# Start step of the fp16 token-weight preparation in the hand-written step plan of a fused MLA and pooling block

A Trainium2 kernel in Tile, reviewed for correctness before it was run.

## The reference

~~~python
import jax, jax.numpy as jnp
from jax import lax
import numpy as np
D_MODEL = 1024
BATCH = 1
SEQ = 2048
DEPTH = 1
GRID_W = 64
CTX_LEN = 256
D_MIX = D_MODEL
D_ATTN = D_MIX // 2
D_POOL = D_MIX - D_ATTN
MLA_HEADS = 4
QK_NOPE_DIM = 128
QK_ROPE_DIM = 64
QK_HEAD_DIM = QK_NOPE_DIM + QK_ROPE_DIM
V_HEAD_DIM = D_ATTN // MLA_HEADS
Q_LORA_RANK = 256
KV_LORA_RANK = 128
ROPE_AXIS_DIM = QK_ROPE_DIM // 2
ROPE_BASE = 10000.0
POOL_WINDOWS = (2, 4, 8, 16)
POOL_GROUPS = len(POOL_WINDOWS)
POOL_GROUP_DIM = D_POOL // POOL_GROUPS
Q_BLOCK = 128
NORM_EPS = 1e-6
OFF_CQ = 0
OFF_CKV = OFF_CQ + Q_LORA_RANK
OFF_KR = OFF_CKV + KV_LORA_RANK
OFF_GA = OFF_KR + QK_ROPE_DIM
OFF_PIN = OFF_GA + D_ATTN
OFF_GP = OFF_PIN + D_POOL
D_IN_PROJ = OFF_GP + D_POOL
kernel_name = "hymba_mla_pool_adaln_prefix"
def _rms(x, g):
    xf = x.astype(jnp.float32)
    y = xf * lax.rsqrt(jnp.mean(xf * xf, axis=-1, keepdims=True) + NORM_EPS)
    return (y * g.astype(jnp.float32)).astype(x.dtype)
def _rotate_half(x):
    x1, x2 = jnp.split(x, 2, axis=-1)
    return jnp.concatenate([-x2, x1], axis=-1)
def _axial_rope_tables(L):
    rows = L // GRID_W
    row = jnp.repeat(jnp.arange(rows, dtype=jnp.float32), GRID_W)
    col = jnp.tile(jnp.arange(GRID_W, dtype=jnp.float32), rows)
    n_freq = ROPE_AXIS_DIM // 2
    inv = ROPE_BASE ** (-jnp.arange(n_freq, dtype=jnp.float32) / n_freq)
    ang_r = row[:, None] * inv
    ang_c = col[:, None] * inv
    ang = jnp.concatenate([ang_r, ang_r, ang_c, ang_c], axis=-1)
    return jnp.cos(ang), jnp.sin(ang)
def _apply_axial_rope(x, cos, sin):
    xr, xc = jnp.split(x, 2, axis=-1)
    rot = jnp.concatenate([_rotate_half(xr), _rotate_half(xc)], axis=-1)
    c = cos[:, None, :]
    s = sin[:, None, :]
    return (x.astype(jnp.float32) * c + rot.astype(jnp.float32) * s).astype(x.dtype)
def _mla_qkv(u, q_lora_g, w_uq, kv_lora_g, w_ukv, q_norm_g, k_norm_g, rope):
    B, L = u.shape[0], u.shape[1]
    cq = u[..., OFF_CQ:OFF_CKV]
    ckv = u[..., OFF_CKV:OFF_KR]
    k_rope = u[..., OFF_KR:OFF_GA]
    q = (_rms(cq, q_lora_g) @ w_uq).reshape(B, L, MLA_HEADS, QK_HEAD_DIM)
    kv = (_rms(ckv, kv_lora_g) @ w_ukv).reshape(B, L, MLA_HEADS, QK_NOPE_DIM + V_HEAD_DIM)
    k_nope, v = kv[..., :QK_NOPE_DIM], kv[..., QK_NOPE_DIM:]
    k = jnp.concatenate(
        [k_nope, jnp.broadcast_to(k_rope[:, :, None, :], (B, L, MLA_HEADS, QK_ROPE_DIM))], axis=-1)
    q = _rms(q, q_norm_g)
    k = _rms(k, k_norm_g)
    if rope is not None:
        cos, sin = rope
        q = jnp.concatenate([q[..., :QK_NOPE_DIM], _apply_axial_rope(q[..., QK_NOPE_DIM:], cos, sin)], axis=-1)
        k = jnp.concatenate([k[..., :QK_NOPE_DIM], _apply_axial_rope(k[..., QK_NOPE_DIM:], cos, sin)], axis=-1)
    tr = lambda t: jnp.transpose(t, (0, 2, 1, 3))
    return tr(q), tr(k), tr(v)
def _attend(q, k, v):
    B, H, Lq, dk = q.shape
    nb = Lq // Q_BLOCK
    scale = QK_HEAD_DIM ** -0.5
    qb = jnp.transpose(q.reshape(B, H, nb, Q_BLOCK, dk), (2, 0, 1, 3, 4))
    def one(qblk):
        s = jnp.einsum('bhqd,bhkd->bhqk', qblk, k).astype(jnp.float32) * scale
        p = jax.nn.softmax(s, axis=-1)
        return jnp.einsum('bhqk,bhkd->bhqd', p.astype(v.dtype), v)
    o = lax.map(one, qb)
    o = jnp.transpose(o, (1, 3, 0, 2, 4)).reshape(B, Lq, H * v.shape[-1])
    return o
def _multiscale_pool(u, w_pool, pool_scale):
    B, L, _ = u.shape
    ug = u.reshape(B, L, POOL_GROUPS, POOL_GROUP_DIM)
    cs = jnp.concatenate(
        [jnp.zeros((B, 1, POOL_GROUPS, POOL_GROUP_DIM), jnp.float32),
         jnp.cumsum(ug.astype(jnp.float32), axis=1)], axis=1)
    t = jnp.arange(L, dtype=jnp.int32)[:, None]
    w = jnp.array(POOL_WINDOWS, dtype=jnp.int32)[None, :]
    lo = jnp.clip(t - w // 2, 0, L)
    hi = jnp.clip(t - w // 2 + w, 0, L)
    g = jnp.arange(POOL_GROUPS, dtype=jnp.int32)[None, :]
    win_sum = cs[:, hi, g, :] - cs[:, lo, g, :]
    cnt = (hi - lo).astype(jnp.float32)[None, :, :, None]
    pooled = (win_sum / cnt - ug.astype(jnp.float32)).astype(u.dtype)
    y = jnp.einsum('blgc,gcd->blgd', pooled, w_pool).reshape(B, L, D_POOL)
    return y * pool_scale
def _branches(u, mla_out, w_pool, pool_scale):
    gate_a = u[..., OFF_GA:OFF_PIN]
    pool_in = u[..., OFF_PIN:OFF_GP]
    gate_p = u[..., OFF_GP:D_IN_PROJ]
    br_a = jax.nn.silu(gate_a) * mla_out
    br_p = jax.nn.silu(gate_p) * _multiscale_pool(pool_in, w_pool, pool_scale)
    return jnp.concatenate([br_a, br_p], axis=-1)
def setup_inputs(seed: int = 0) -> dict:
    key = jax.random.key(seed)
    ks = jax.random.split(key, 20)
    f32 = jnp.float32
    nrm = lambda k, shape, s: jax.random.normal(k, shape, f32) * s
    return {
        "x": nrm(ks[0], (BATCH, SEQ, D_MODEL), 1.0),
        "c": nrm(ks[1], (BATCH, D_MODEL), 1.0),
        "ctx": nrm(ks[2], (BATCH, CTX_LEN, D_MODEL), 1.0),
        "c_ctx": nrm(ks[3], (D_MODEL,), 1.0),
        "w_mod": nrm(ks[4], (DEPTH, D_MODEL, 3 * D_MODEL), 0.5 * D_MODEL ** -0.5),
        "b_mod": nrm(ks[5], (DEPTH, 3 * D_MODEL), 0.02),
        "norm_g": 1.0 + nrm(ks[6], (DEPTH, D_MODEL), 0.1),
        "w_in": nrm(ks[7], (DEPTH, D_MODEL, D_IN_PROJ), D_MODEL ** -0.5),
        "q_lora_g": 1.0 + nrm(ks[8], (DEPTH, Q_LORA_RANK), 0.1),
        "w_uq": nrm(ks[9], (DEPTH, Q_LORA_RANK, MLA_HEADS * QK_HEAD_DIM), Q_LORA_RANK ** -0.5),
        "kv_lora_g": 1.0 + nrm(ks[10], (DEPTH, KV_LORA_RANK), 0.1),
        "w_ukv": nrm(ks[11], (DEPTH, KV_LORA_RANK, MLA_HEADS * (QK_NOPE_DIM + V_HEAD_DIM)), KV_LORA_RANK ** -0.5),
        "q_norm_g": 1.0 + nrm(ks[12], (DEPTH, QK_HEAD_DIM), 0.1),
        "k_norm_g": 1.0 + nrm(ks[13], (DEPTH, QK_HEAD_DIM), 0.1),
        "w_pool": nrm(ks[14], (DEPTH, POOL_GROUPS, POOL_GROUP_DIM, POOL_GROUP_DIM), POOL_GROUP_DIM ** -0.5),
        "pool_scale": 1.0 + nrm(ks[15], (DEPTH, D_POOL), 0.1),
        "w_out": nrm(ks[16], (DEPTH, D_MIX, D_MODEL), D_MIX ** -0.5),
    }
def reference(x, c, ctx, c_ctx, w_mod, b_mod, norm_g, w_in, q_lora_g, w_uq, kv_lora_g, w_ukv,
              q_norm_g, k_norm_g, w_pool, pool_scale, w_out):
    L = x.shape[1]
    rope = _axial_rope_tables(L)
    for l in range(DEPTH):
        mod = jax.nn.silu(c) @ w_mod[l] + b_mod[l]
        shift, scale, gate = jnp.split(mod, 3, axis=-1)
        mod_c = jax.nn.silu(c_ctx) @ w_mod[l] + b_mod[l]
        shift_c, scale_c, gate_c = jnp.split(mod_c, 3, axis=-1)
        h = _rms(x, norm_g[l]) * (1.0 + scale[:, None, :]) + shift[:, None, :]
        hc = _rms(ctx, norm_g[l]) * (1.0 + scale_c) + shift_c
        u = h @ w_in[l]
        uc = hc @ w_in[l]
        q, k, v = _mla_qkv(u, q_lora_g[l], w_uq[l], kv_lora_g[l], w_ukv[l],
                           q_norm_g[l], k_norm_g[l], rope)
        qc, kc, vc = _mla_qkv(uc, q_lora_g[l], w_uq[l], kv_lora_g[l], w_ukv[l],
                              q_norm_g[l], k_norm_g[l], None)
        k_all = jnp.concatenate([kc, k], axis=2)
        v_all = jnp.concatenate([vc, v], axis=2)
        attn = _attend(q, k_all, v_all)
        y = _branches(u, attn, w_pool[l], pool_scale[l]) @ w_out[l]
        x_new = x + gate[:, None, :] * y
        if l < DEPTH - 1:
            attn_c = _attend(qc, kc, vc)
            yc = _branches(uc, attn_c, w_pool[l], pool_scale[l]) @ w_out[l]
            ctx = ctx + gate_c * yc
        x = x_new
    return x
_drawn_inputs = setup_inputs
def setup_inputs(seed=0):
    import zlib
    import numpy as np
    out = dict(_drawn_inputs(seed))
    spreads = {}
    factors = {'ctx': 8.0,
     'c_ctx': 8.0,
     'b_mod': 5.518,
     'norm_g': 2.944,
     'q_lora_g': 8.0,
     'w_uq': 4.885,
     'kv_lora_g': 8.0,
     'q_norm_g': 8.0,
     'k_norm_g': 8.0,
     'pool_scale': 4.402}
    for name, (base, spread) in spreads.items():
        noise = np.random.default_rng([zlib.crc32(name.encode()), seed]).standard_normal(out[name].shape)
        drawn = base * np.exp(spread * noise) if base else spread * noise
        out[name] = __import__('jax').numpy.asarray(drawn.astype(out[name].dtype))
    for name, factor in factors.items():
        out[name] = (out[name] * factor).astype(out[name].dtype)
    return out
~~~

## The kernel before

This version read memory that it had not written, or went out of bounds:

~~~text
RuntimeError: Attempt to read data for sbuf tensor W330_1716 (id: 285) accessed memory that's potentially conflicting with
  - W34_206 (line 72, id: 52)
~~~

Parts that the change does not touch are left out, as marked.

~~~python
from contextlib import ExitStack
import concourse.bass as bass
import concourse.tile as tile
from concourse import mybir
from concourse.masks import make_identity
from concourse._compat import with_exitstack
F32 = mybir.dt.float32
F32R = mybir.dt.float32r
F16 = mybir.dt.float16
AF = mybir.ActivationFunctionType
ALU = mybir.AluOpType
AX = mybir.AxisListType
S, L, D = 2048, 256, 1024
KT = D // 128
H = 4
DN, DR, DV = 128, 64, 128
DQK = DN + DR
QR = 256
NTOK = 448
HB = 256
NKEY = L + S
NJ = NKEY // 128
EPS = 1e-6
SCALE = DQK ** -0.5
KW = 1536
QKG, VG, PG = 2.0 ** 11, 2.0 ** 12, 15.0
LN2 = 0.6931471805599453
BUFS = {"W": 5, "B": 8, "M": 6, "T": 10, "U": 5}
STARTUP = "X0 N0 L0 K0 X1 A0 N1 B0 L1 C0 A1 D0 L2 E0 B1 K1 L3 G0 A2 E1 G1 C1 D1 B2 C2 A3 B3 E2 K2 F0 G2 R0 C3 K3 D2 E3 R1 R2 D3 G3 R3"
KPS = (8, 4, 0, 3)
LO_POOL = ((1, 0), (1, 1))
WLO_POOL = (0, 3)
TOK_ORDER = [(hf, k) for hf in (0, 1, "c", 2, 3, 4, 5, 6, 7) for k in range(2)]
TOK_STEPS = (0, 1, 5, 9, 14, 18, 27, 29, 30, 42, 48, 52, 55, 58, 63, 69, 72, 76)
AT = (0, 0, 2, 4, 6)
X_AT = {0: "c", 11: 2}
PROD_AT = {"c": (6, 3), 2: (16, 1), 4: (35, 3), 6: (54, 1)}
GATE_AT = (25, 3)
TW_AT = (12, 2)
KV_AT = 79
Q_AT = 87
ATT_AT = 88
ATT_N = 2
ATT_MAX = 18
LAG = 28
LAG_END, LAG_LAST = 28, 22
K_PF = (3, 5)
WO_AT = (1, 4, 7, 10, 13, 15, 17, 18)
BR_AT = 16
CHUNKS = ((0, 512), (512, 512), (1024, 512), (1536, 512), (2048, 256))
G_A, G_PIN, G_P = 448, 960, 1472
@with_exitstack
def tile_hybrid_block(ctx: ExitStack, tc: tile.TileContext, x, c, cx, c_ctx, w_mod, b_mod, norm_g,
                      w_in, q_lora_g, w_uq, kv_lora_g, w_ukv, q_norm_g, k_norm_g, w_pool,
                      pool_scale, w_out, rope_t, edge_t, out):
    nc = tc.nc
    x, cx, out = x[0], cx[0], out[0]
    w_mod, w_in, w_uq, w_ukv, w_pool, w_out = (w[0] for w in (w_mod, w_in, w_uq, w_ukv, w_pool, w_out))
    b_mod, norm_g, q_lora_g, kv_lora_g = b_mod[0], norm_g[0], q_lora_g[0], kv_lora_g[0]
    q_norm_g, k_norm_g, pool_scale, c = q_norm_g[0], k_norm_g[0], pool_scale[0], c[0]
    cst = ctx.enter_context(tc.tile_pool(name="cst", bufs=1))
    sb = ctx.enter_context(tc.tile_pool(name="sb", bufs=1))
    sm = ctx.enter_context(tc.tile_pool(name="sm", bufs=3))
    ps = ctx.enter_context(tc.tile_pool(name="ps", bufs=1, space=bass.MemoryType.PSUM))
    dr = ctx.enter_context(tc.tile_pool(name="dr", bufs=1, space=bass.MemoryType.DRAM))
    PBUFS = {"A": 5, "X": 2, "O": 1}
    uid = [0]
    def nm(s):
        uid[0] += 1
        return f"{s}{uid[0]}"
    def st(tag, shape, dt=F32):
        return sb.tile([128] + list(shape), dt, tag=tag, bufs=BUFS[tag], name=nm(tag))
    def pt(tag, shape=(512,), dt=F32):
        return ps.tile([128, *shape], dt, tag=tag, bufs=PBUFS[tag], name=nm("p" + tag))
    def small(n, tag):
        return sm.tile([128, n], F32, tag=tag, name=nm(tag))
    def split(src, hi, lo, eng=None):
        a = nc.scalar.activation(out=hi, in_=src, func=AF.Copy)
        (eng or nc.vector).tensor_tensor(out=lo, in0=src, in1=hi if hi.dtype == F16 else hi.bitcast(F32),
                                         op=ALU.subtract)
        return a.ins
    def rsqrt_mean(ssq, n, k, tag, gain=1.0):
        t = small(k, tag + "m")
        nc.vector.tensor_scalar(out=t, in0=ssq, scalar1=1.0 / (n * gain * gain), scalar2=EPS / (gain * gain),
                                op0=ALU.mult, op1=ALU.add)
        r = small(k, tag + "r")
        nc.gpsimd.tensor_tensor(out=r, in0=t, in1=nhalf[:, :k], op=ALU.pow)
        return r
    kd = dr.tile([H, 128, 3, NKEY], F16, name="kd")
    vd = dr.tile([128, NJ, 2, 128], F16, name="vd")
    qd = dr.tile([128, H * 4, 512, 2], F16, name="qd")
    qrd = dr.tile([128, 2 * 4, 512, 2], F16, name="qrd")
    gad = dr.tile([H, 128, S], F32, name="gad")
    brd = dr.tile([2, H, 128, S], F32, name="brd")
    gated = dr.tile([D], F32, name="gated")
    rvd = dr.tile([16, 512], F32, name="rvd")
    wd = dr.tile([12, 128, 2, KT, 128], F16, name="wd")
    ident = cst.tile([128, 128], F32, name="ident")
    make_identity(nc, ident)
    ident16 = cst.tile([128, 128], F16, name="ident16")
    nc.vector.tensor_copy(out=ident16, in_=ident)
    nhalf = cst.tile([128, 8], F32, name="nhalf")
    nc.vector.memset(nhalf, -0.5)
    junk = cst.tile([128, D], mybir.dt.bfloat16, name="junk")
    ones = cst.tile([128, 1], F32, name="ones")
    nc.vector.memset(ones, 1.0)
    ones2 = cst.tile([128, 128], F32, name="ones2")
    nc.vector.memset(ones2, 1.0)
    ssw = cst.tile([128, 20], F32, name="ssw")
    scl = cst.tile([128, 16], F32, name="scl")
    unscl = cst.tile([128, 14], F32, name="unscl")
    acs, shs = cst.tile([128, KT, 2], F32, name="acs"), cst.tile([128, KT, 2], F32, name="shs")
    queue = []
    def order(a, b, why):
        tc.add_manual_dep(b, a.name, mybir.DependencyInfo(mybir.DependencyClass.NoSync, mybir.DependencyReason.DATA),
                          reason=why)
    def load(out, in_):
        d = nc.sync.dma_start(out=out, in_=in_)
        if queue:
            if queue[-1] is not None:
                order(queue[-1], d.ins, "order of the first loads")
            queue.append(d.ins)
    queue.append(None)
    def to_cols(vecs, name):
        rows = st("T", [128])
        n = 0
        for v in vecs:
            k = v.shape[0] // 128
            load(out=rows[n:n + k, :], in_=v.rearrange("(a b) -> a b", b=128))
            n += k
        p = pt("X")
        nc.tensor.transpose(p[:, :n], rows[0:n, :], ident[0:n, 0:n])
        col = cst.tile([128, n], F32, name=name)
        nc.vector.tensor_copy(out=col, in_=p[:, :n])
        return col
    ccol = to_cols((c, c_ctx), "ccol")
    sc = cst.tile([128, 16], F32, name="sc")
    nc.scalar.activation(out=sc, in_=ccol, func=AF.Silu)
    half_src = {"c": (cx, 0)}
    for i in range(8):
        half_src[i] = (x, i * HB)
    xt = {}
    def load_x(hf):
        src, t0 = half_src[hf]
        t = st("B", [2, D])
        xt[hf] = t
        for k in range(2):
            load(out=t[:, k], in_=src[t0 + k * 128:t0 + (k + 1) * 128, :])
            ssq = small(1, "xs")
            nc.scalar.activation(out=junk, in_=t[:, k], func=AF.Square, accum_out=ssq)
            r = rsqrt_mean(ssq, D, 1, "x")
            nc.vector.tensor_scalar(out=t[:, k], in0=t[:, k], scalar1=r, scalar2=None, op0=ALU.mult)
    FORDER = [(f, g) for g in range(H) for f in (G_PIN, G_P, G_A)]
    wq = []
    wraw16 = {}
    def load_w(n):
        if n >= 12:
            w = st("M", [2, KT, 128], F16)
            load(out=w, in_=wd[n % 12])
            wq.append(w)
            return
        f, g = FORDER[n % 12]
        raw = st("M", [KT, 128])
        load(out=raw, in_=w_in[:, f + g * 128:f + (g + 1) * 128].rearrange("(k p) n -> p k n", p=128))
        w = st("B", [2, KT, 128], F32R)
        split(raw, w[:, 0], w[:, 1])
        wraw16[n] = raw
        wq.append(w)
    def scale_of(c, cols, bound=1.0):
        p = pt("X")
        nc.tensor.matmul(p[:, 0:cols.stop - cols.start], lhsT=ones2, rhs=ssw[:, cols], start=True, stop=True)
        t = small(1, "sca")
        nc.vector.reduce_sum(t, p[:, 0:cols.stop - cols.start], axis=AX.X)
        nc.vector.tensor_scalar(out=t, in0=t, scalar1=bound * 2.0 ** -30, scalar2=1e-30, op0=ALU.mult, op1=ALU.add)
        nc.gpsimd.tensor_tensor(out=scl[:, c:c + 1], in0=t, in1=nhalf[:, 0:1], op=ALU.pow)
    def unscale(c, a, b):
        nc.vector.tensor_tensor(out=unscl[:, c:c + 1], in0=scl[:, a:a + 1], in1=scl[:, b:b + 1], op=ALU.mult)
        nc.vector.reciprocal(out=unscl[:, c:c + 1], in_=unscl[:, c:c + 1])
    def split16(src, hi, lo, scale):
        nc.scalar.activation(out=hi, in_=src, func=AF.Copy, scale=scale)
        nc.vector.scalar_tensor_tensor(out=lo, in0=src, scalar=scale, in1=hi, op0=ALU.mult, op1=ALU.subtract)
    def square(src, c, scale=1.0):
        n = 1
        for k in src.shape[1:]:
            n *= k
        o = junk[:, 0:n]
        if len(src.shape) == 3:
            o = o.rearrange("p (a b) -> p a b", a=src.shape[1])
        nc.scalar.activation(out=o, in_=src, func=AF.Square, scale=scale, accum_out=ssw[:, c:c + 1])
    def store_w16(n):
        raw = wraw16.pop(n)
        square(raw, n)
        yield
        scale_of(n, slice(n, n + 1))
        unscale(n, n, 13)
        w = st("M", [2, KT, 128], F16)
        split16(raw, w[:, 0], w[:, 1], scl[:, n:n + 1])
        nc.sync.dma_start(out=wd[n], in_=w)
    def mod_scale(si):
        for i, v in enumerate((ac, shc)):
            square(v[:, :, si], 16 + 2 * si + i, (32.0, 1.0)[i])
        scale_of(13 + si, slice(16 + 2 * si, 18 + 2 * si), 2.0)
        for o, v in ((acs, ac), (shs, shc)):
            nc.vector.tensor_scalar(out=o[:, :, si], in0=v[:, :, si], scalar1=scl[:, 13 + si:14 + si], scalar2=None,
                                    op0=ALU.mult)
    wt16 = []
    def tok_weights():
        scale_of(12, slice(12, 16))
        for si in range(2):
            unscale(12 + si, 12, 13 + si)
        w = st("W", [2, KT, NTOK], F16)
        wt16.append(w)
        for kk in range(4):
            yield
            raw = st("M", [2, NTOK])
            load(out=raw, in_=w_in[kk * 256:(kk + 1) * 256, 0:NTOK].rearrange("(k p) n -> p k n", p=128))
            k = slice(2 * kk, 2 * kk + 2)
            split16(raw, w[:, 0, k], w[:, 1, k], scl[:, 12:13])
    wth = [st("B", [2304], F32R) for _ in range(2)]
    wtl = st("W", [4608], F32R)
    wtok = [[w[:, 0:1792].rearrange("p (k n) -> p k n", k=4) for w in wth],
            [wtl[:, i * 1792:(i + 1) * 1792].rearrange("p (k n) -> p k n", k=4) for i in range(2)]]
    uk = [wth[0][:, 1792:2304], wtl[:, 3584:4096]]
    def load_wtok(kk):
        raw = st("M", [2, NTOK])
        load(out=raw, in_=w_in[kk * 256:(kk + 1) * 256, 0:NTOK].rearrange("(k p) n -> p k n", p=128))
        k0 = kk % 2 * 2
        split(raw, wtok[0][kk // 2][:, k0:k0 + 2, :], wtok[1][kk // 2][:, k0:k0 + 2, :],
              nc.gpsimd if kk in WLO_POOL else None)
        square(raw, 12 + kk)
    scv = sc.rearrange("p (s k) -> p k s", k=KT)
    modc = cst.tile([128, 4, 4, 2], F32, name="modc")
    ac, shc = cst.tile([128, KT, 2], F32, name="ac"), cst.tile([128, KT, 2], F32, name="shc")
    accx = [st("M", [2, 512]) for _ in range(2)]
    hT = {}
    for hf in range(2):
        hw = st("W", [2, KT, HB], F32R)
        hT[hf] = (hw[:, 0], hw[:, 1])
    def produce(t, hf, k2):
# ... lines 240 to 385 left out
    edge = cst.tile([128, 4, 16], F32, name="edge")
    nc.sync.dma_start(out=edge, in_=edge_t.partition_broadcast(128))
    gr = cst.tile([128, 2, 2, DR], F32, name="gr")
# ... lines 389 to 401 left out
    gmx = cst.tile([128, 2, 4], F32, name="gmx")
    nc.vector.tensor_reduce(out=gmx, in_=gpm.rearrange("p s (a b) -> p s a b", a=4), op=ALU.max, axis=AX.X)
    gm = cst.tile([128, 8], F32, name="gm")
# ... lines 405 to 415 left out
    gqk = cst.tile([128, 1], F32, name="gqk")
# ... lines 417 to 428 left out
    def tok(hf, k):
# ... lines 430 to 457 left out
        kr = sm.tile([128, DR], F32, tag="krp", bufs=2, name=nm("kr"))
        if is_c:
            nc.gpsimd.tensor_tensor(out=kr, in0=u[:, 384:448], in1=kg, op=ALU.mult)
        else:
            rq = rsqrt_mean(ssq[:, 0:1], QR, 1, "cq")
            nc.vector.tensor_scalar(out=u[:, 0:256], in0=u[:, 0:256], scalar1=rq, scalar2=None, op0=ALU.mult)
            kr2 = sm.tile([128, DR], F32, tag="krq", bufs=2, name=nm("kr2"))
# ... lines 465 to 563 left out
    pinc = cst.tile([128, H, 16], F32, name="pinc")
    nc.vector.memset(pinc, 0.0)
    gpc = cst.tile([128, H, 8], F32, name="gpc")
# ... lines 567 to 694 left out
    for i in range(5):
        plan.setdefault(TW_AT[0] + TW_AT[1] * i, []).append(g)
    g = gate_row()
    for i in range(10):
# ... lines 699 to 727 left out
    NP = 2 * len(blocks)
    TP, RS = {}, {}
# ... lines 730 to 791 left out
    O = {}
# ... lines 793 to 841 left out
    def norm(n):
# ... lines 843 to 849 left out
        rr = sm.tile([4, 128], F32, tag="rr", bufs=2, name=nm("rr"))
# ... lines 851 to 939 left out
    PER = 10
    WO_PF = {26: (0, 0), 27: (0, 1), 28: (1, 0), 29: (1, 1)}
# ... lines 942 to 966 left out
    FORM = ((1, "A00", "B00"), (6, "S2", "T2"), (5, "S1", "T1"), (7, "S3", "T3"), (2, "A01", "B10"),
# ... lines 968 to 1115 left out
_INS = ['x', 'c', 'ctx', 'c_ctx', 'w_mod', 'b_mod', 'norm_g', 'w_in', 'q_lora_g', 'w_uq', 'kv_lora_g',
        'w_ukv', 'q_norm_g', 'k_norm_g', 'w_pool', 'pool_scale', 'w_out']
_TABS = ('rope_t', 'edge_t')
def _shape_tables():
    import numpy as np
    row = np.repeat(np.arange(S // 64, dtype=np.float32), 64)
    colp = np.tile(np.arange(64, dtype=np.float32), S // 64)
# ... lines 1123 to 1136 left out
def kernel(**inputs):
# ... lines 1138 to 1146 left out
    for name, a in vals:
        arrays[f"in_{name}_dram"] = a
        args.append(nc.dram_tensor(f"in_{name}_dram", a.shape, _mybir.dt.from_np(a.dtype), kind="ExternalInput").ap())
    args.append(nc.dram_tensor("out_0_dram", (1, S, D), F32, kind="ExternalOutput").ap())
# ... lines 1151 to 1155 left out
~~~

## The change

The kernel interleaves its projection steps with side jobs placed by step number. One job, `tok_weights`, scales the first 448 columns of `w_in`, splits them into fp16 high and low halves, and keeps them in one `W` tile for the token projections after the first two half-blocks. The change starts this job at step 5 instead of step 12, still one piece every two steps. The whole tile is then written before the context tokens, which are projected at steps 14 and 18, read it.

~~~diff
--- before.py
+++ after.py
@@ -35,9 +35,9 @@
 AT = (0, 0, 2, 4, 6)
 X_AT = {0: "c", 11: 2}
 PROD_AT = {"c": (6, 3), 2: (16, 1), 4: (35, 3), 6: (54, 1)}
 GATE_AT = (25, 3)
-TW_AT = (12, 2)
+TW_AT = (5, 2)
 KV_AT = 79
 Q_AT = 87
 ATT_AT = 88
 ATT_N = 2
~~~

## The check

The check is the build for the chip, then a run in the instruction-level simulator with its race detector on. The run must end, and the outputs must be finite and agree with the reference within bounds. The ways it can end:

A. it passes
B. a data race: two accesses to the same memory (SBUF, PSUM or DRAM) that nothing orders, a PSUM bank conflict among them
C. a semaphore race: a wait that different increments can meet, or an increment or clear that is not ordered with a wait and can change what the wait sees
D. deadlock or hang: instructions wait on each other for ever, whether the build finds the cycle, the simulator stops, or the run times out
E. NaN or inf turns up in an output or on the way
F. wrong values: finite, but they differ from the reference by more than the check allows
G. a read of memory that was never written or still holds another tile's data, or an access out of bounds
H. the build refuses the kernel: no space, an operand or instruction that the hardware rules do not allow, or a check of the builder such as low-precision accumulation
I. the chip stops the program with an error

## The review, before the run

**What the old message points at.** `W330` was read where the bytes still belonged to `W34`, a tile from the start-up phase. `tok_weights` allocates `w = st("W", [2, KT, NTOK], F16)` and fills two of the eight k-slices per piece. It yields before each piece, so five calls are needed: one for scales and allocation, four for data. The plan loop `for i in range(5)` supplies exactly five.

**Old trip.** The calls fall at steps 12, 14, 16, 18 and 20. `TOK_ORDER` puts `"c"` third, and `TOK_STEPS` gives it steps 14 and 18. `unscale(12 + si, 12, 13 + si)` for both streams indicates that the context uses this fp16 tile. At step 14 at most k-slices 0 and 1 were written, so a full contraction reads stale bytes. That fits the message.

**New trip.** The calls fall at 5, 7, 9, 11 and 13. Slices 0-1, 2-3, 4-5 and 6-7 are written at 7, 9, 11 and 13. All eight precede step 14 in program order, so Tile can order each write before its read. Steps 0, 1, 5 and 9 belong to halves 0 and 1, which appear to use the F32R `wtok` tiles.

**W slots (5).** `wtl`, the two `hT` tiles, the context tile and `wt16` make five. The stale owner in the old run was a start-up tile, so that slot had seen no other tenant by step 14; taking it at step 7 should evict nothing. The block produced from step 16 meets the same five holders as before, and the old version got through the build with them.

**M slots (6).** Each piece adds one short-lived `raw`, used by `split16` and then released. From about step 18 `load_w(n >= 12)` should also begin taking `M` tiles. The new interval therefore looks no more crowded than the old one.

**Scale inputs.** `scale_of(12, slice(12, 16))` needs `ssw` columns 12 to 15, written by `square(raw, 12 + kk)` in `load_wtok`, which the K entries of `STARTUP` appear to run. `unscale` also needs `scl` columns 13 and 14 from `mod_scale`. Its call site is left out, but context production starts at step 6 and should need `acs` and `shs` from the same call. A call before the step loop is the likely arrangement. A call between steps 5 and 6 would leave an unwritten read.

**PSUM and races.** `scale_of` takes one `X` bank out of two and frees it after `reduce_sum`. No manual semaphores are involved, and Tile derives the dependencies. The `wd` round trip is unchanged.

**Numerics.** The same values, scales and split are computed, only earlier. Columns 12 and 13 of `unscl` and column 12 of `scl` belong to this job, since `store_w16` uses columns 0 to 11.

**Least trusted place.** The context activations are produced at `PROD_AT["c"] = (6, 3)`, and the loop that expands this is not shown. Two steps end at 9, which is safe. Four steps end at 15, one past the first context read at 14, and would give the same kind of failure on another `W` tile. The entry `4: (35, 3)` bounds the count. Eight steps would end at 56, after token step 48 of half 4, so a block seems to take four steps. The 256-token context may then need two, but a common `range(4)` is possible. The old error cannot settle this, because the weight tile fails first either way.

The weight-tile suspicion closes with exact numbers. The production count and the `mod_scale` placement stay open, and the rest of the plan looks consistent.

A 61%, B 1%, C 1%, D 6%, E 3%, F 4%, G 21%, H 2%, I 1%.

Forecast: A.

## The result

The version read memory that it had not written, or went out of bounds.

~~~text
RuntimeError: Attempt to read data for sbuf tensor B237_1253 (id: 213) accessed memory that's potentially conflicting with
  - B82_477 (line 72, id: 85)
~~~

## The repair

A later version passed the same check. Against the failing version:

~~~diff
--- before.py
+++ after.py
@@ -28,19 +28,19 @@
 BUFS = {"W": 5, "B": 8, "M": 6, "T": 10, "U": 5}
 STARTUP = "X0 N0 L0 K0 X1 A0 N1 B0 L1 C0 A1 D0 L2 E0 B1 K1 L3 G0 A2 E1 G1 C1 D1 B2 C2 A3 B3 E2 K2 F0 G2 R0 C3 K3 D2 E3 R1 R2 D3 G3 R3"
 KPS = (8, 4, 0, 3)
 LO_POOL = ((1, 0), (1, 1))
 WLO_POOL = (0, 3)
 TOK_ORDER = [(hf, k) for hf in (0, 1, "c", 2, 3, 4, 5, 6, 7) for k in range(2)]
 TOK_STEPS = (0, 1, 5, 9, 14, 18, 27, 29, 30, 42, 48, 52, 55, 58, 63, 69, 72, 76)
 AT = (0, 0, 2, 4, 6)
 X_AT = {0: "c", 11: 2}
-PROD_AT = {"c": (6, 3), 2: (16, 1), 4: (35, 3), 6: (54, 1)}
+PROD_AT = {"c": (6, 2), 2: (16, 1), 4: (35, 3), 6: (54, 1)}
 GATE_AT = (25, 3)
 TW_AT = (5, 2)
 KV_AT = 79
 Q_AT = 87
 ATT_AT = 88
 ATT_N = 2
 ATT_MAX = 18
 LAG = 28
 LAG_END, LAG_LAST = 28, 22
~~~

## Why

**Which line.** The fault is in a line that the change did not touch: `PROD_AT = {"c": (6, 3), ...}`. It places the pieces of the context's activations at step 6 and every third step after that. `TOK_ORDER` puts `"c"` third, so its two token blocks fall on entries 4 and 5 of `TOK_STEPS`, which are steps 14 and 18. The repair changes only this stride, from 3 to 2, and the same check then passes.

**The arithmetic.** The loop that expands `PROD_AT` is left out, so the number of pieces has to be inferred.
- Stride 3 gives steps 6, 9, 12, 15. Three pieces end at 12, before the first context read at 14. The fourth falls at 15, after it.
- Stride 2 gives 6, 8, 10, 12. Four pieces end before 14. A fifth would fall at 14 itself.

So four pieces explain both runs. Five would fit only if a piece placed on step 14 were emitted before that step's token work. Three would not explain the failure if the token block reads its input on its own step. The header `def produce(t, hf, k2):` fits four pieces, if `k2` counts pairs of the `KT = 8` slices.

**How the message comes about.** The activation tile takes its slot at its first write. With four pieces, three have been emitted by step 14. The token block contracts over the whole of D, so it also reads slices that the piece at step 15 would write. That write comes later in the code, so Tile has no earlier write on which to make the read wait. The unwritten part of the slot still belongs to the tile that held it before, and the simulator refuses the read: `B237_1253` against `B82_477`.

The tag fits too. An fp16 high and low pair of shape `[2, KT, HB]` takes 2 × 8 × 256 × 2 = 8192 bytes per partition, exactly the size of a `[2, D]` fp32 tile with tag `B`. That `B237` is this tile is inferred, since its allocation is left out.

**What the change did.** `TW_AT = (5, 2)` runs the five calls of `tok_weights` at steps 5, 7, 9, 11 and 13. Under `(12, 2)` they ran at 12, 14, 16, 18 and 20, and the run stopped on `W330_1716`. The earlier version also had `(6, 3)` for the context. Its weight tile had at most slices 0 and 1 by step 14, while the activation tile, if it has four pieces, lacked only the last one. A contraction running up the slices meets the missing weights first. The change removed that first failure and the run then reached the second.

**The repair.** The stride of 2 puts every needed write ahead of the read in code order, so the dependency exists. That cures the fault; it does not merely quiet the checker, and the passing run includes the comparison with the reference. The other entries of `PROD_AT`, and `X_AT`, stay as they were and have no part in it. `TW_AT` also stays, and the new value removed the `W330` stop.

**Not settled.** The evidence does not show the exact number of pieces, which tile `B82` was, or which instruction made the read. Whether `(6, 2)` together with the old `TW_AT` would fail again on the weight tile was not run; the arithmetic says it would.

## On a chip

It would do harm on a chip: with no earlier write to wait for, the first context block would be projected from leftover bytes in the last slices, and the keys and values of that block's tokens would be wrong, with nothing in the printed code to report it. This rests on the code order of the steps and on Tile's dependency tracking; no run on a chip is shown.

## The review in hindsight

The review found the place and the number of pieces that best explains both runs: "Four steps end at 15, one past the first context read at 14, and would give the same kind of failure". It still forecast A and put 21% on G.

The step that went wrong is "The 256-token context may then need two". It let the number of pieces scale with the number of tokens, which nothing printed shows, although the same sentence allowed that "a common `range(4)` is possible". The header `def produce(t, hf, k2):` names the piece `k2`, which points to pairs of the `KT = 8` slices, a count of four that does not depend on token count. The review's own bound from `4: (35, 3)` had already led it to four for half-block 4.

The phrase "on another `W` tile" was also unchecked. An fp16 pair `[2, KT, HB]` is 8192 bytes, the size of the `[2, D]` tiles under tag `B`, and so the count of five `W` holders that includes a context tile was doubtful.

The remark "The old error cannot settle this, because the weight tile fails first either way" was sound, as was the trace of `tok_weights` to steps 7 through 13.

## What to carry to other kernels

When a plan places producers and consumers by step number, compute the last step of every producer, start plus stride times (pieces minus one), and compare it with the first step of each reader. A change that moves one operand's writes ahead of a read has to be checked against every other operand of that read, because the first error can hide the next. Tile orders a read only after writes that stand before it in the code, so a late piece can show up as a read of the slot's earlier tile, or of memory never written.
